# Start-up order, weight ring and staging buffers, pool-weight loading, sample v output and final tile of a four-layer decode/prefill trunk kernel

A Trainium2 kernel in raw Bass for eight cores, reviewed for correctness before it was run.

## The reference

~~~python
import jax, jax.numpy as jnp
from jax import lax
import numpy as np
D_MODEL = 1024
BATCH = 8
SEQ = 2048
DEPTH = 4
DEC_BATCH = 128
DEC_SEQ = 8
PAST_LEN = 16384
PAGE_SIZE = 128
E_MIX = 2 * D_MODEL
HEAD_DIM = 128
W_A = 6 * HEAD_DIM
W_B = 4 * HEAD_DIM
W_C = E_MIX - W_A - W_B
N_HEADS_A = W_A // HEAD_DIM
CHUNK = 128
POOL_WINDOWS = (2, 4, 8, 16)
N_POOL_GROUPS = len(POOL_WINDOWS)
POOL_GW = W_B // N_POOL_GROUPS
POOL_BUF = max(POOL_WINDOWS) - 1
CONV_W = 3
CONV_BUF = CONV_W - 1
EPS = 1e-6
IN_WIDTHS = (W_A, W_A, W_A, W_B, W_B, W_C, W_C, W_C, W_C)
IN_TOTAL = sum(IN_WIDTHS)
IN_SPLITS = tuple(int(s) for s in np.cumsum(IN_WIDTHS)[:-1])
kernel_name = "hymba_style_gmlp_pool_shortconv_decode_step"
def rmsnorm(x, g):
    xf = x.astype(jnp.float32)
    y = xf * lax.rsqrt(jnp.mean(xf * xf, axis=-1, keepdims=True) + EPS) * g.astype(jnp.float32)
    return y.astype(x.dtype)
def chunk_gmlp(u, v, v_g, w_s, b_s):
    bt, L, _ = v.shape
    vn = rmsnorm(v, v_g)
    n_chunks = -(-L // CHUNK)
    pad = n_chunks * CHUNK - L
    vp = jnp.pad(vn, ((0, 0), (0, pad), (0, 0)))
    vp = vp.reshape(bt, n_chunks, CHUNK, N_HEADS_A, HEAD_DIM)
    mask = jnp.tril(jnp.ones((CHUNK, CHUNK), dtype=bool))
    w_m = jnp.where(mask[None], w_s, jnp.zeros_like(w_s))
    s = jnp.einsum('hts,bcshd->bcthd', w_m, vp) + b_s.T[None, None, :, :, None]
    s = s.reshape(bt, n_chunks * CHUNK, W_A)[:, :L]
    return u * s, vn
def pool_mixer(p, buf, start_pos, w_pg, pool_scale):
    bt, L, _ = p.shape
    pp = jnp.concatenate([buf, p], axis=1)
    cs = jnp.cumsum(pp.astype(jnp.float32), axis=1)
    cs0 = jnp.pad(cs, ((0, 0), (1, 0), (0, 0)))
    pos = start_pos + jnp.arange(L, dtype=jnp.int32)
    hi = cs0[:, POOL_BUF + 1:POOL_BUF + 1 + L]
    outs = []
    for gi, w in enumerate(POOL_WINDOWS):
        c0, c1 = gi * POOL_GW, (gi + 1) * POOL_GW
        lo = cs0[:, POOL_BUF + 1 - w:POOL_BUF + 1 - w + L, c0:c1]
        cnt = jnp.minimum(pos + 1, w).astype(jnp.float32)[None, :, None]
        mean = (hi[..., c0:c1] - lo) / cnt
        d = (mean - p[..., c0:c1].astype(jnp.float32)).astype(p.dtype)
        outs.append(jnp.einsum('bld,de->ble', d, w_pg[gi]))
    out = jnp.concatenate(outs, axis=-1) * pool_scale
    return out, pp[:, -POOL_BUF:]
def short_conv(xc, bg, cg, buf, conv_w):
    L = xc.shape[1]
    cx = cg * xc
    cp = jnp.concatenate([buf, cx], axis=1)
    y = conv_w[0] * cp[:, 0:L] + conv_w[1] * cp[:, 1:L + 1] + conv_w[2] * cp[:, 2:L + 2]
    return bg * y, cp[:, -CONV_BUF:]
def trunk_layer(x, pool_buf, conv_buf, start_pos, pre_g, w_in, v_g, w_s, b_s,
                w_pg, pool_scale, conv_w, w_out, post_g):
    h = rmsnorm(x, pre_g)
    proj = jnp.einsum('bld,de->ble', h, w_in)
    u, v, z_a, p, z_b, xc, bg, cg, z_c = jnp.split(proj, IN_SPLITS, axis=-1)
    a_out, vn = chunk_gmlp(u, v, v_g, w_s, b_s)
    b_out, new_pool = pool_mixer(p, pool_buf, start_pos, w_pg, pool_scale)
    c_out, new_conv = short_conv(xc, bg, cg, conv_buf, conv_w)
    mix = jnp.concatenate([a_out * jax.nn.silu(z_a), b_out * jax.nn.silu(z_b),
                           c_out * jax.nn.silu(z_c)], axis=-1)
    out = jnp.einsum('ble,ed->bld', mix, w_out)
    return x + rmsnorm(out, post_g), new_pool, new_conv, vn
def setup_inputs(seed: int = 0) -> dict:
    key = jax.random.key(seed)
    ks = jax.random.split(key, 16)
    f = jnp.float32
    nrm = lambda k, s: jax.random.normal(k, s, dtype=f)
    return {
        "x_prompt": nrm(ks[0], (BATCH, SEQ, D_MODEL)),
        "x_sample": nrm(ks[1], (DEC_BATCH, DEC_SEQ, D_MODEL)),
        "state_pool": nrm(ks[2], (DEPTH, DEC_BATCH, POOL_BUF, W_B)),
        "state_conv": nrm(ks[3], (DEPTH, DEC_BATCH, CONV_BUF, W_C)) * 0.5,
        "pre_norm_g": 1.0 + 0.05 * nrm(ks[4], (DEPTH, D_MODEL)),
        "w_in": nrm(ks[5], (DEPTH, D_MODEL, IN_TOTAL)) * D_MODEL ** -0.5,
        "v_norm_g": 1.0 + 0.05 * nrm(ks[6], (DEPTH, W_A)),
        "w_spatial": nrm(ks[7], (DEPTH, N_HEADS_A, CHUNK, CHUNK)) * CHUNK ** -0.5,
        "b_spatial": 1.0 + 0.1 * nrm(ks[8], (DEPTH, N_HEADS_A, CHUNK)),
        "w_pool_group": nrm(ks[9], (DEPTH, N_POOL_GROUPS, POOL_GW, POOL_GW)) * POOL_GW ** -0.5,
        "pool_scale": 1.0 + 0.1 * nrm(ks[10], (DEPTH, W_B)),
        "conv_w": nrm(ks[11], (DEPTH, CONV_W, W_C)) * CONV_W ** -0.5,
        "w_out": nrm(ks[12], (DEPTH, E_MIX, D_MODEL)) * E_MIX ** -0.5,
        "post_norm_g": 1.0 + 0.05 * nrm(ks[13], (DEPTH, D_MODEL)),
    }
def reference(x_prompt, x_sample, state_pool, state_conv, pre_norm_g, w_in, v_norm_g,
              w_spatial, b_spatial, w_pool_group, pool_scale, conv_w, w_out, post_norm_g):
    hp = x_prompt
    hs = x_sample
    pool_p, conv_p, pool_s, conv_s, v_s = [], [], [], [], []
    zero_pool = jnp.zeros((x_prompt.shape[0], POOL_BUF, W_B), x_prompt.dtype)
    zero_conv = jnp.zeros((x_prompt.shape[0], CONV_BUF, W_C), x_prompt.dtype)
    for l in range(DEPTH):
        params = (pre_norm_g[l], w_in[l], v_norm_g[l], w_spatial[l], b_spatial[l],
                  w_pool_group[l], pool_scale[l], conv_w[l], w_out[l], post_norm_g[l])
        hp, npool, nconv, _ = trunk_layer(hp, zero_pool, zero_conv, 0, *params)
        pool_p.append(npool)
        conv_p.append(nconv)
        hs, npool, nconv, vn = trunk_layer(hs, state_pool[l], state_conv[l], PAST_LEN, *params)
        pool_s.append(npool)
        conv_s.append(nconv)
        v_s.append(vn)
    return (hp, hs, jnp.stack(pool_p), jnp.stack(conv_p), jnp.stack(pool_s),
            jnp.stack(conv_s), jnp.stack(v_s))
~~~

## The kernel before

This version passed the check below.

Parts that the change does not touch are left out, as marked.

~~~python
import numpy as np
from contextlib import ExitStack
import concourse.bass as bass
import concourse.mybir as mybir
from concourse.bass_utils import run_bass_kernel_spmd
F32 = mybir.dt.float32
BF16 = mybir.dt.bfloat16
AF = mybir.ActivationFunctionType
ALU = mybir.AluOpType
DEPTH = 4
D = 1024
SEQ = 2048
NCORE = 8
SB = 16
ST = 8
WA, WB, WC = 768, 512, 768
EIN = 6400
EPS = 1e-6
OFF_U, OFF_V, OFF_ZA, OFF_P, OFF_ZB, OFF_XC, OFF_BG, OFF_CG, OFF_ZC = (
    0, 768, 1536, 2304, 2816, 3328, 4096, 4864, 5632)
POOL_W = (2, 4, 8, 16)
GROUPS = [
    ([0, 1, 2, 3, 4, 5], [(0, 3, False), (3, 3, False)]),
    ([6, 7, 8, 9, 10, 11], [(0, 3, False), (3, 3, False)]),
    ([12, 13, 14, 15, 16], [(0, 2, False), (2, 3, True)]),
]
GT = 6
GTOK = GT * 128
NSLOT = 14
NSCR = 10
NX = 4
NHI = 3
NHO = 2
NT = 17
C32_MASKP = 0
C32_MASKS = 1
C32_N = 2
PH = 16
def _host_consts():
    t = np.arange(128)
    tp = t[:, None]
    tt = t[None, :]
    cb = np.eye(128, dtype=np.float32)
# ... lines 44 to 62 left out
W_ORDER = _w_order()
W_READ = []
# ... lines 65 to 73 left out
class Q:
    def __init__(self, h, sem, is_pe=False):
        self.h = h
        self.sem = sem
        self.count = 0
        self.waited = {}
        self.is_pe = is_pe
class DSem:
    def __init__(self, sem, shared=False):
        self.sem = sem
        self.count = 0
        if shared:
            SHARED[id(sem)] = self
SHARED = {}
def toks_of(rs):
    out = []
    for r in rs:
# ... lines 91 to 93 left out
    return out
def emit(q, fn, reads=(), writes=(), dsem=None, extra=()):
    deps = {}
    def add(tok):
        if tok is None:
            return
# ... lines 100 to 113 left out
    for k, (s, v) in deps.items():
        if q.is_pe and s is q.sem:
            continue
        if q.waited.get(k, 0) >= v:
            continue
        q.h.wait_ge(s, v)
        q.waited[k] = v
    ins = fn(q.h)
    if dsem is not None:
        dsem.count += 16
        ins.then_inc(dsem.sem, 16)
        tok = (dsem.sem, dsem.count)
    else:
        q.count += 1
        ins.then_inc(q.sem, 1)
        tok = (q.sem, q.count)
    for w in writes:
# ... lines 131 to 137 left out
def build_nc():
    nc = bass.Bass("TRN2", target_bir_lowering=False)
    def din(name, shape):
        return nc.dram_tensor(name, list(shape), F32, kind="ExternalInput").ap()
    def dout(name, shape):
        return nc.dram_tensor(name, list(shape), F32, kind="ExternalOutput").ap()
    x_p = din("x_p", [SEQ, D])
    x_s = din("x_s", [128, D])
    sp_in = din("sp_in", [DEPTH, 128, 4 * 15 * SB])
    sc_in = din("sc_in", [DEPTH, 128, 6 * 32])
    pre_g = din("pre_g", [DEPTH, 128, D])
    post_g = din("post_g", [DEPTH, 128, D])
    v_g = din("v_g", [DEPTH, 128, WA])
    w_in = din("w_in", [DEPTH, 128, 8 * EIN])
    w_sp = din("w_sp", [DEPTH, 128, 6 * 128])
    w_sm = din("w_sm", [DEPTH, 128, 6 * 128])
    b_sp = din("b_sp", [DEPTH, 128, 2 * 768])
    w_pg = din("w_pg", [DEPTH, 4, 128, 128])
    pscale_d = din("pscale", [128, DEPTH * 4])
    convw_d = din("convw", [128, DEPTH * 6 * 3])
    w_out = din("w_out", [DEPTH, 128, 16 * D])
    cstb_d = din("cstb", [128, 128])
    cst32_d = din("cst32", [128, C32_N * 128])
    icnt_d = din("icnt", [128, 4 * PH])
    y_p = dout("y_p", [SEQ, D])
    y_s = dout("y_s", [128, D])
    nsp_p = dout("nsp_p", [DEPTH, 128, 4 * PH])
    nsc_p = dout("nsc_p", [DEPTH, 128, 12])
# ... lines 166 to 168 left out
    xd = nc.dram_tensor("xd", [NT, 128, D], F32).ap()
    hd = nc.dram_tensor("hd", [NT, 128, D], BF16).ap()
    with ExitStack() as es:
        E = es.enter_context
        def sb(name, shape, dt):
            return E(nc.sbuf_tensor("sb_" + name, list(shape), dt))
        PE = Q(nc.tensor, E(nc.semaphore("s_pe")), is_pe=True)
        ACT = Q(nc.scalar, E(nc.semaphore("s_act")))
        DVE = Q(nc.vector, E(nc.semaphore("s_dve")))
        POOL = Q(nc.gpsimd, E(nc.semaphore("s_pool")))
        SP = Q(nc.sync, E(nc.semaphore("s_sp")))
        all_dsems = []
        def mk_dsem(name, shared=False):
            d = DSem(E(nc.semaphore(name)), shared)
            all_dsems.append(d)
            return d
        ps = E(nc.psum_tensor("ps", [128, 4096], F32))
# ... lines 186 to 193 left out
        pscale = sb("pscale", [128, DEPTH * 4], F32)
        convw = sb("convw", [128, DEPTH * 6 * 3], F32)
        histc = sb("histc", [128, 6, 32], F32)
        scarry = sb("scarry", [128, 6, 32], F32)
        ccarry = sb("ccarry", [128, 6, 2], F32)
        pbs = sb("pbs", [128, 4, 23 * SB], F32)
        pbuf = sb("pbuf", [128, 4, PH + GTOK], F32)
        pw = sb("pw", [128, 2, PH + GTOK], F32)
        icnt = sb("icnt", [128, 4, PH], F32)
        stats = sb("stats", [128, 8], F32)
        pre_bc = sb("pre_bc", [128, D], F32)
        post_bc = sb("post_bc", [128, D], F32)
        vg_bc = sb("vg_bc", [128, WA], F32)
        b_bc = sb("b_bc", [128, 2, 768], F32)
        xs = sb("xs", [128, NX, D], F32)
        hin = sb("hin", [128, NHI, D], BF16)
        hout = sb("hout", [128, NHO, D], BF16)
        hT = sb("hT", [128, 8, GTOK], BF16)
        mix = sb("mix", [128, 16, GTOK], BF16)
        vn = sb("vn", [128, GT, WA], BF16)
        wout = sb("wout", [128, 16, D], BF16)
        ring = sb("ring", [128, NSLOT * 1024], BF16)
        scr = sb("scr", [128, NSCR, 512], F32)
        R = {n: Res() for n in (
            "c32", "neghalf", "czero", "wmt", "bdt", "wpg", "pscale", "convw", "histc",
            "scarry", "ccarry", "icnt", "pre_bc", "post_bc", "vg_bc", "b_bc", "cid")}
        R_pbs = [Res() for _ in range(4)]
        R_pbuf = [Res() for _ in range(4)]
        R_pw = [Res(), Res()]
        R_xs = [Res() for _ in range(NX)]
        R_hin = [Res() for _ in range(NHI)]
        R_hout = [Res() for _ in range(NHO)]
        R_xd = [Res() for _ in range(NT)]
        R_hd = [Res() for _ in range(NT)]
        R_hT = [Res() for _ in range(GT)]
        R_mix = [[Res() for _ in range(2)] for _ in range(16)]
        R_vn = [Res() for _ in range(GT)]
        R_scr = [Res() for _ in range(NSCR)]
        R_stat = [Res() for _ in range(8)]
        R_wout = [Res() for _ in range(4)]
        d_setup = mk_dsem("d_setup", True)
        d_setup_sw = mk_dsem("d_setup_sw", True)
        d_cid = mk_dsem("d_cid")
        d_xs = [mk_dsem(f"d_xs{j}") for j in range(NX)]
        d_hT = [mk_dsem(f"d_hT{j}") for j in range(GT)]
        d_hout = [mk_dsem(f"d_hout{j}") for j in range(NHO)]
        d_par = {n: mk_dsem("d_" + n) for n in ("pre", "post", "vg", "b", "pbs", "histc")}
        d_pw = [mk_dsem(f"d_pw{j}") for j in range(2)]
        d_vs = mk_dsem("d_vs")
        d_nsp = mk_dsem("d_nsp", True)
        d_nsc = mk_dsem("d_nsc", True)
        d_wout = [mk_dsem(f"d_wout{i}") for i in range(4)]
        d_ring = [mk_dsem(f"d_r{i}") for i in range(16)]
        st_bank = [0]
        def alloc_banks(n=1):
            p = st_bank[0]
            if n == 2 and p % 2 == 1:
# ... lines 251 to 255 left out
        st_scr = [0]
        def alloc_scr(n=1):
            p = st_scr[0]
            if p + n > NSCR:
# ... lines 260 to 262 left out
        st_stat = [0]
        def alloc_stat():
            p = st_stat[0]
            st_stat[0] = (p + 1) % 8
            return p
        def bank(b, n=512):
            return ps[:, 512 * b:512 * b + n]
        slot_res = [Res() for _ in range(NSLOT)]
# ... lines 271 to 275 left out
        def ring_try_alloc():
# ... lines 277 to 293 left out
            ring_state["pos"] = pos + n
            idx = ring_state["n"]
            ring_state["n"] += 1
            ds = d_ring[idx % 16]
            prev_tok = (ds.sem, ds.count) if ds.count > 0 else None
            ncols = item["ncols"]
            view = ring[:, pos * 1024:pos * 1024 + 8 * ncols].rearrange("p (k e) -> p k e", k=8)
            a.ap = view
            src = w_in[item["l"]][:, 8 * item["r0"]:8 * (item["r0"] + ncols)]
            flat = ring[:, pos * 1024:pos * 1024 + 8 * ncols]
            emit(POOL, lambda g: g.dma_start(out=flat, in_=src), writes=a.res, dsem=ds,
                 extra=[prev_tok] if prev_tok else [])
            return True
        def pump():
            while ring_try_alloc():
                pass
        def release(a):
            for s in a.slots:
                slot_owner[s] = None
            pump()
        def need(a):
            guard = 0
            while not hasattr(a, "slots"):
                assert ring_try_alloc(), "weight ring deadlock (increase NSLOT)"
                guard += 1
                assert guard < 100
# ... lines 320 to 322 left out
        for (g, l) in pass_list:
# ... lines 324 to 328 left out
            wsched[(g, l)] = d
        def act(out, in_, func, reads, writes, scale=1.0, accum=None):
            kw = {}
            if accum is not None:
                kw["accum_out"] = accum
            return emit(ACT, lambda a: a.activation(out=out, in_=in_, func=func, scale=scale, **kw),
                        reads=reads, writes=writes)
        def dve_tt(out, in0, in1, op, reads, writes):
            return emit(DVE, lambda v: v.tensor_tensor(out=out, in0=in0, in1=in1, op=op),
                        reads=reads, writes=writes)
        def dve_stt(out, in0, scalar, in1, op0, op1, reads, writes):
            return emit(DVE, lambda v: v.scalar_tensor_tensor(out=out, in0=in0, scalar=scalar, in1=in1,
                                                              op0=op0, op1=op1),
                        reads=reads, writes=writes)
        def dve_copy(out, in_, reads, writes):
            return emit(DVE, lambda v: v.tensor_copy(out, in_), reads=reads, writes=writes)
        def rstd_from(si):
            col = stats[:, si:si + 1]
            emit(POOL, lambda g: g.tensor_scalar(out=col, in0=col, scalar1=EPS, scalar2=None, op0=ALU.add),
# ... lines 348 to 350 left out
            return col
        st_rot = {"xs": 0, "hin": 0, "hout": 0}
        def rot(name, n):
            p = st_rot[name]
            st_rot[name] = (p + 1) % n
            return p
        def setup_loads():
            emit(SP, lambda s_: s_.dma_start(out=c32[:].rearrange("p a b -> p (a b)"), in_=cst32_d),
                 writes=[R["c32"]], dsem=d_setup)
            emit(SP, lambda s_: s_.dma_start(out=pscale[:], in_=pscale_d), writes=[R["pscale"]], dsem=d_setup)
            emit(SP, lambda s_: s_.dma_start(out=convw[:], in_=convw_d), writes=[R["convw"]], dsem=d_setup)
            emit(SP, lambda s_: s_.dma_start(out=icnt[:].rearrange("p a b -> p (a b)"), in_=icnt_d),
                 writes=[R["icnt"]], dsem=d_setup)
        def setup_pool():
            emit(POOL, lambda g_: g_.dma_start(out=cstb[:], in_=cstb_d), writes=[R["cid"]], dsem=d_cid)
            emit(POOL, lambda g_: g_.memset(neghalf[:], -0.5), writes=[R["neghalf"]])
            emit(POOL, lambda g_: g_.memset(czero[:], 0.0), writes=[R["czero"]])
            for gi in range(4):
                emit(DVE, lambda v_, gi=gi: v_.memset(pbuf[:, gi, 0:PH], 0.0), writes=[R_pbuf[gi]])
        def warm_up():
            act(stats[:, 0:1], czero[:, 0:1], AF.Square, reads=[R["czero"]], writes=[R_stat[0]])
            emit(DVE, lambda v_: v_.memset(mix[:, 0, 0:512], 0.0), writes=R_mix[0])
            def fill(pe):
                for _ in range(24):
                    ins = pe.matmul(bank(7), lhsT=mix[:, 0, 0:128], rhs=mix[:, 0, 0:512], start=True, stop=True)
                return ins
            emit(PE, fill, reads=R_mix[0], writes=[bank_res[7]])
        def setup_wpg():
            emit(POOL, lambda g_: g_.dma_start(out=wpg[:], in_=w_pg.rearrange("l g d e -> d (l g) e")),
                 writes=[R["wpg"]], dsem=d_setup_sw)
        def stage_spatial(src, i):
            emit(SP, lambda q: q.dma_start(out=pw[:, i, 0:768], in_=src), writes=[R_pw[i]], dsem=d_pw[i])
        def mask_spatial(dst, dname, i, mask):
            dve_tt(dst[:], pw[:, i, 0:768].rearrange("p (a b) -> p a b", a=6),
                   c32[:, mask, :].unsqueeze(1).to_broadcast([128, 6, 128]), ALU.mult,
                   reads=[R_pw[i], R["c32"]], writes=[R[dname]])
        def load_sample_layer(l):
            emit(SP, lambda q: q.dma_start(out=pbs[:, :, 0:15 * SB],
                                           in_=sp_in[l].rearrange("p (g t) -> p g t", g=4)),
                 writes=R_pbs, dsem=d_par["pbs"])
            emit(SP, lambda q: q.dma_start(out=histc[:].rearrange("p c k -> p (c k)"), in_=sc_in[l]),
                 writes=[R["histc"]], dsem=d_par["histc"])
        def load_pre(l, q=SP):
            emit(q, lambda q: q.dma_start(out=pre_bc[:], in_=pre_g[l]), writes=[R["pre_bc"]], dsem=d_par["pre"])
        def load_post(l):
            emit(SP, lambda q: q.dma_start(out=post_bc[:], in_=post_g[l]), writes=[R["post_bc"]], dsem=d_par["post"])
        def load_vg(l):
            emit(SP, lambda q: q.dma_start(out=vg_bc[:], in_=v_g[l]), writes=[R["vg_bc"]], dsem=d_par["vg"])
        def load_b(l):
            emit(SP, lambda q: q.dma_start(out=b_bc[:].rearrange("p a b -> p (a b)"), in_=b_sp[l]),
                 writes=[R["b_bc"]], dsem=d_par["b"])
        def wout_piece(l, k):
            src = w_out[l].rearrange("p (k d) -> p k d", k=16)
            q4 = k // 4
            ex = toks_of([R_wout[q4]]) if k % 4 == 0 else []
            emit(POOL, lambda q: q.dma_start(out=wout[:, k, :], in_=src[:, k, :]), dsem=d_wout[q4], extra=ex)
            if k % 4 == 3:
                R_wout[q4].w = (d_wout[q4].sem, d_wout[q4].count)
                R_wout[q4].r = {}
        def load_x(l, t, q=SP):
            s = rot("xs", NX)
            if l == 0:
# ... lines 413 to 419 left out
        def load_hT(j, t):
            emit(SP, lambda q: q.dma_start_transpose(out=hT[:, :, j * 128:(j + 1) * 128], in_=hd[t]),
                 reads=[R_hd[t]], writes=[R_hT[j]], dsem=d_hT[j])
        def norm_rows(s, dst, R_dst):
            si = alloc_stat()
            ju = alloc_scr()
# ... lines 426 to 430 left out
        def norm_to_hd(s, t):
            o = rot("hout", NHO)
            norm_rows(s, hout[:, o, :], R_hout[o])
            emit(SP, lambda q: q.dma_start(out=hd[t], in_=hout[:, o, :]), reads=[R_hout[o]], writes=[R_hd[t]],
                 dsem=d_hout[o])
        def t_job(j, s):
            b = alloc_banks()
            pb = bank(b).bitcast(BF16)
            def tr(pe):
                for k in range(8):
                    ins = pe.transpose(out=pb[:, k * 128:(k + 1) * 128], in_=hin[:, s, k * 128:(k + 1) * 128],
# ... lines 442 to 446 left out
        def v_job(g, l, j):
# ... lines 448 to 450 left out
            W = wsched[(g, l)]
            is_s = (t == 16)
            b = alloc_banks(2)
            def vjob(pe):
                for (c0, n, bo) in ((0, 512, 0), (512, 256, 1)):
                    for k in range(8):
                        ins = pe.matmul(ps[:, 512 * (b + bo):512 * (b + bo) + n],
                                        lhsT=hT[:, k, j * 128:(j + 1) * 128],
                                        rhs=W[f"v{bo}"].ap[:, k, 0:n], start=(k == 0), stop=(k == 7))
                return ins
            emit(PE, vjob, reads=[R_hT[j]] + W["v0"].res + W["v1"].res, writes=[bank_res[b], bank_res[b + 1]])
            vps = ps[:, 512 * b:512 * b + WA]
            si = alloc_stat()
            ju = alloc_scr()
            act(scr[:, ju, :].bitcast(BF16)[:, 0:WA], vps, AF.Square, reads=[bank_res[b], bank_res[b + 1]],
                writes=[R_scr[ju], R_stat[si]], scale=float(WA) ** -0.5, accum=stats[:, si:si + 1])
            rs = rstd_from(si)
            if is_s:
                sv = alloc_scr(2)
                R_sv = [R_scr[sv], R_scr[sv + 1]]
                stg = scr[:, sv:sv + 2, :].rearrange("p a b -> p (a b)")[:, 0:WA]
                dve_stt(stg, vps, rs, vg_bc[:], ALU.mult, ALU.mult,
                        reads=[bank_res[b], bank_res[b + 1], R_stat[si], R["vg_bc"]], writes=R_sv)
                emit(SP, lambda q: q.dma_start(out=vs_o[l], in_=stg), reads=R_sv, dsem=d_vs)
                dve_copy(vn[:, j, :], stg, reads=R_sv, writes=[R_vn[j]])
            else:
                dve_stt(vn[:, j, :], vps, rs, vg_bc[:], ALU.mult, ALU.mult,
                        reads=[bank_res[b], bank_res[b + 1], R_stat[si], R["vg_bc"]], writes=[R_vn[j]])
        def in_job(b, wa, sts_i):
            j0, n, _ = sts_i
            N = n * 128
            def f(pe):
                for k in range(8):
                    ins = pe.matmul(bank(b, N), lhsT=wa.ap[:, k, :], rhs=hT[:, k, j0 * 128:j0 * 128 + N],
                                    start=(k == 0), stop=(k == 7))
                return ins
            emit(PE, f, reads=[R_hT[j0 + jj] for jj in range(n)] + wa.res, writes=[bank_res[b]])
        def np_of(sts_i):
            j0, n, is_s = sts_i
            return (n - 1 if is_s else n) * 128
        def p_job(g, l, gi, si_):
            sti = GROUPS[g][1][si_]
            j0, n, is_s = sti
            b = alloc_banks()
            in_job(b, need(wsched[(g, l)][("p", gi)]), sti)
            Np = np_of(sti)
            act(pbuf[:, gi, PH + j0 * 128:PH + j0 * 128 + Np], bank(b, Np), AF.Copy,
                reads=[bank_res[b]], writes=[R_pbuf[gi]])
            if is_s:
                act(pbs[:, gi, 15 * SB:23 * SB], ps[:, 512 * b + Np:512 * b + Np + 128], AF.Copy,
                    reads=[bank_res[b]], writes=[R_pbs[gi]])
        later = []
        def later_pop(n):
            for _ in range(min(n, len(later))):
                later.pop(0)()
        def window_ops(src, n0, n, step, w, R_src):
            cur, R_cur, off, k = src, R_src, 0, 1
            buf = 0
# ... lines 509 to 519 left out
            return cur[:, n0 - off:n0 - off + n], R_cur
        def pool_vec(g, l, gi):
            tiles, sts = GROUPS[g]
            w = POOL_W[gi]
# ... lines 524 to 545 left out
        def zb_job(g, l, gi, si_):
            sti = GROUPS[g][1][si_]
            N = sti[1] * 128
            b = alloc_banks()
            in_job(b, need(wsched[(g, l)][("zb", gi)]), sti)
            gz = alloc_scr()
            act(scr[:, gz, 0:N], bank(b, N), AF.Silu, reads=[bank_res[b]], writes=[R_scr[gz]])
            return gz
        def wpg_job(g, l, gi, si_, gz):
            j0, n, _ = GROUPS[g][1][si_]
            N = n * 128
            b = alloc_banks()
            dv = mix[:, 6 + gi, j0 * 128:j0 * 128 + N]
            emit(PE, lambda pe: pe.matmul(bank(b, N), lhsT=wpg[:, l * 4 + gi, :], rhs=dv, start=True, stop=True),
                 reads=[R_mix[6 + gi][si_], R["wpg"]], writes=[bank_res[b]])
            dve_stt(dv, bank(b, N), pscale[:, l * 4 + gi:l * 4 + gi + 1], scr[:, gz, 0:N], ALU.mult, ALU.mult,
                    reads=[bank_res[b], R_scr[gz], R["pscale"]], writes=[R_mix[6 + gi][si_]])
        def pool_state_out(l):
            emit(SP, lambda q: q.dma_start(
                out=nsp_p[l].rearrange("p (a b) -> p a b", a=4), in_=pbuf[:, :, 512:512 + PH]),
                 reads=R_pbuf, dsem=d_nsp)
            emit(SP, lambda q: q.dma_start(out=nsp_s[l].rearrange("p (g t) -> p g t", g=4),
                                           in_=pbs[:, :, 8 * SB:23 * SB]),
                 reads=R_pbs, dsem=d_nsp)
        def out_job(g, l, j, s):
            tiles, sts = GROUPS[g]
            t = tiles[j]
            si_ = 0 if j < sts[1][0] else 1
            b = alloc_banks(2)
            def ojob(pe):
                for half in range(2):
                    for k in range(16):
# ... lines 578 to 589 left out
            def post():
                tm = alloc_scr(2)
                tmap = scr[:, tm:tm + 2, :].rearrange("p a b -> p (a b)")
                dve_stt(tmap, ops_, rs, post_bc[:], ALU.mult, ALU.mult,
                        reads=[bank_res[b], bank_res[b + 1], R_stat[si], R["post_bc"]],
                        writes=[R_scr[tm], R_scr[tm + 1]])
                dve_tt(xs[:, s, :], xs[:, s, :], tmap, ALU.add,
                       reads=[R_xs[s], R_scr[tm], R_scr[tm + 1]], writes=[R_xs[s]])
                if l == DEPTH - 1:
                    dst = y_s if t == 16 else y_p[t * 128:(t + 1) * 128, :]
                    emit(SP, lambda q: q.dma_start(out=dst, in_=xs[:, s, :]), reads=[R_xs[s]], dsem=d_xs[s])
                else:
                    emit(SP, lambda q: q.dma_start(out=xd[t], in_=xs[:, s, :]), reads=[R_xs[s]],
                         writes=[R_xd[t]], dsem=d_xs[s])
            return post
        def conv_state_out(l):
            emit(SP, lambda q: q.dma_start(out=nsc_p[l], in_=ccarry[:].rearrange("p a b -> p (a b)")),
                 reads=[R["ccarry"]], dsem=d_nsc)
            emit(SP, lambda q: q.dma_start(out=nsc_s[l], in_=scarry[:].rearrange("p a b -> p (a b)")),
                 reads=[R["scarry"]], dsem=d_nsc)
        def pool_phase(g, l, order, hook):
            nst = len(GROUPS[g][1])
            done = [0] * 4
            for i, (gi, si_) in enumerate(order):
                p_job(g, l, gi, si_)
                done[gi] += 1
                if done[gi] == nst:
# ... lines 617 to 619 left out
        def v_phase(g, l, hook):
            W = wsched[(g, l)]
# ... lines 622 to 628 left out
        def a_phase(g, l, hook):
            W = wsched[(g, l)]
            sts = GROUPS[g][1]
            for h in range(6):
# ... lines 633 to 635 left out
                for si_, sti in enumerate(sts):
                    j0, n, is_s = sti
                    N = n * 128
# ... lines 639 to 650 left out
                for si_, (j0, n, is_s) in enumerate(sts):
                    N = n * 128
                    npr = n - 1 if is_s else n
                    b = alloc_banks()
                    def sjob(pe, b=b, j0=j0, n=n, npr=npr):
                        for jj in range(n):
                            o = ps[:, 512 * b + jj * 128:512 * b + (jj + 1) * 128]
# ... lines 658 to 665 left out
                    for (c0, m, k) in ((0, npr, 0), (npr, n - npr, 1)):
                        if m == 0:
                            continue
                        bv = b_bc[:, k, h * 128:(h + 1) * 128]
                        o_ = scr[:, sm, c0 * 128:(c0 + m) * 128]
                        i_ = ps[:, 512 * b + c0 * 128:512 * b + (c0 + m) * 128]
                        if m > 1:
                            bv = bv.unsqueeze(1).to_broadcast([128, m, 128])
                            o_ = o_.rearrange("p (n t) -> p n t", n=m)
                            i_ = i_.rearrange("p (n t) -> p n t", n=m)
                        dve_tt(o_, i_, bv, ALU.add, reads=[bank_res[b], R["b_bc"]], writes=[R_scr[sm]])
                    dve_tt(mix[:, h, j0 * 128:j0 * 128 + N], scr[:, sm, 0:N], scr[:, t1, 0:N], ALU.mult,
                           reads=[R_scr[sm], R_scr[t1]], writes=[R_mix[h][si_]])
                later_pop(4 if g == 2 else 2)
                if h < 4:
                    if h == 3:
                        later_pop(len(later))
                    gzs = [zb_job(g, l, h, si_) for si_ in range(len(sts))]
                    release(W[("zb", h)])
                    for si_ in range(len(sts)):
                        wpg_job(g, l, h, si_, gzs[si_])
                hook(h)
        def c_phase(g, l, hook):
            W = wsched[(g, l)]
            sts = GROUPS[g][1]
            for c in range(6):
                wzc = need(W[("zc", c)])
# ... lines 693 to 697 left out
                for si_, sti in enumerate(sts):
                    j0, n, is_s = sti
                    N = n * 128
# ... lines 701 to 757 left out
                release(wbg)
                hook(c)
        def run_pass(pi):
            g, l = pass_list[pi]
            tiles, sts = GROUPS[g]
            nt = len(tiles)
            last = pi == len(pass_list) - 1
            nxt = None if last else pass_list[pi + 1]
            ntiles = [] if last else GROUPS[nxt[0]][0]
            gmaj = [(gi, si_) for gi in range(4) for si_ in range(2)]
            xq = []
            if pi == 0:
                load_pre(0, ACT)
                sl = [load_x(0, 0), load_x(0, 1)]
                sl += [load_x(0, 2, ACT), load_x(0, 3)]
                def after_x(k):
                    POOL.h.wait_ge(d_xs[k].sem, 16)
                    POOL.waited[id(d_xs[k].sem)] = 16
                warm_up()
                after_x(0)
                ring_try_alloc()
                norm_rows(sl[0], hin[:, 0, :], R_hin[0])
                after_x(1)
                ring_try_alloc()
                norm_rows(sl[1], hin[:, 1, :], R_hin[1])
                sl.append(load_x(0, 4))
                t_job(0, 0)
                after_x(2)
                ring_try_alloc()
                ring_try_alloc()
                norm_rows(sl[2], hin[:, 2, :], R_hin[2])
                sl.append(load_x(0, 5))
                t_job(1, 1)
                after_x(3)
                pump()
                setup_loads()
                load_vg(0)
                t_job(2, 2)
                def hook(i):
                    if i < 3:
                        norm_rows(sl[3 + i], hin[:, i, :], R_hin[i])
                    if i >= 1 and i < 4:
                        t_job(2 + i, i - 1)
                    later_pop(2 if i > 4 else 0)
                pool_phase(g, l, [(gi, si_) for si_ in range(2) for gi in range(4)], hook)
                setup_wpg()
                w32 = mix[:, 10:12, :].rearrange("p k t -> p (k t)").bitcast(F32)
                R_w32 = R_mix[10] + R_mix[11]
                emit(SP, lambda q: q.dma_start(out=w32, in_=w_sp[0]), writes=R_w32, dsem=d_pw[1])
                load_b(0)
            else:
                def hook(i):
                    if i == 2:
                        while carry_over:
                            carry_over.pop(0)()
                    elif i > 2:
                        later_pop(2 if g == 2 else 1)
                pool_phase(g, l, gmaj, hook)
            wo = list(range(16)) if g == 0 else []
            init_t = list(GROUPS[pi + 1][0]) if pi < 2 else []
            init_s = []
            def init_load():
                if init_t:
                    t = init_t.pop(0)
                    init_s.append((load_x(0, t), t))
            if pi == 1:
                load_pre(0)
            def hook(j):
                if wo:
                    wout_piece(l, wo.pop(0))
                if j >= 3 or nt - j <= 3:
                    init_load()
                later_pop(2 if g == 2 else 1)
                if pi == 0 and j == 4:
                    dve_tt(wmt[:], w32.rearrange("p (a b) -> p a b", a=6),
                           c32[:, C32_MASKP, :].unsqueeze(1).to_broadcast([128, 6, 128]), ALU.mult,
                           reads=R_w32 + [R["c32"]], writes=[R["wmt"]])
            v_phase(g, l, hook)
            if g == 0:
                load_post(l)
            def hook(h):
                if g == 2 and h == 3:
                    pool_state_out(l)
                if wo:
                    wout_piece(l, wo.pop(0))
                if init_s:
                    norm_to_hd(*init_s.pop(0))
                    init_load()
            a_phase(g, l, hook)
            def hook(c):
                if wo:
                    wout_piece(l, wo.pop(0))
                if c == 1 and (g == 0 or pi == 1) and l + 1 < DEPTH:
                    load_pre(l + 1)
                if c == 0 and g == 2 and l + 1 < DEPTH:
                    load_vg(l + 1)
                    load_b(l + 1)
                if c == 0 and g == 1:
                    load_sample_layer(l)
                if c == 4:
                    for k in range(3):
                        xq.append(load_x(l, tiles[k]))
            c_phase(g, l, hook)
            if g == 2:
                conv_state_out(l)
            stage = None
            if g == 1:
                stage_spatial(w_sm[l], 0)
                stage = lambda: mask_spatial(bdt, "bdt", 0, C32_MASKS)
            elif g == 2 and l + 1 < DEPTH:
                stage_spatial(w_sp[l + 1], 1)
                stage = lambda: mask_spatial(wmt, "wmt", 1, C32_MASKP)
            for k, t in enumerate(ntiles):
                load_hT(k, t)
            norm_l = l + 1 < DEPTH
            pend_norm = []
            for j in range(nt):
                post = out_job(g, l, j, xq[j])
                while pend_norm:
                    pend_norm.pop(0)()
                post()
                if norm_l:
                    pend_norm.append(lambda s=xq[j], t=tiles[j]: norm_to_hd(s, t))
                if j + 3 < nt:
                    xq.append(load_x(l, tiles[j + 3]))
                if j == 2 and stage is not None:
                    stage()
            carry_over.extend(pend_norm)
# ... lines 886 to 889 left out
        for dsm in all_dsems:
            if dsm.count:
                nc.sync.wait_ge(dsm.sem, dsm.count)
    return nc
_CACHE = {}
def kernel(x_prompt, x_sample, state_pool, state_conv, pre_norm_g, w_in, v_norm_g,
# ... lines 896 to 912 left out
    convw = np.ascontiguousarray(
        conv_w.reshape(DEPTH, 3, 6, 128).transpose(3, 0, 2, 1).reshape(128, DEPTH * 6 * 3))
    win_k = w_in.reshape(DEPTH, 8, 128, EIN).transpose(0, 2, 1, 3)
    win_r = np.ascontiguousarray(np.concatenate(
        [win_k[:, :, :, c0:c0 + n].reshape(DEPTH, 128, 8 * n) for _, c0, n in W_ORDER], axis=2))
    wout_r = np.ascontiguousarray(
        w_out.reshape(DEPTH, 16, 128, D).transpose(0, 2, 1, 3).reshape(DEPTH, 128, 16 * D))
    wsp_t = np.ascontiguousarray(w_spatial.transpose(0, 3, 1, 2).reshape(DEPTH, 128, 6 * 128))
    wsm_t = np.ascontiguousarray(np.repeat(np.repeat(
        w_spatial[:, :, :ST, :ST].transpose(0, 3, 1, 2), SB, axis=1), SB, axis=3).reshape(DEPTH, 128, 6 * 128))
    sc_t = state_conv.reshape(DEPTH, NCORE, SB, 2, 6, 128).transpose(1, 0, 5, 4, 3, 2)
    sp_t = state_pool.reshape(DEPTH, NCORE, SB, 15, 4, 128).transpose(1, 0, 5, 4, 3, 2)
    in_maps = []
    for b in range(NCORE):
        in_maps.append({
            "x_p": x_prompt[b],
            "x_s": np.ascontiguousarray(x_sample[SB * b:SB * (b + 1)].transpose(1, 0, 2).reshape(128, D)),
            "sp_in": np.ascontiguousarray(sp_t[b].reshape(DEPTH, 128, 4 * 15 * SB)),
            "sc_in": np.ascontiguousarray(sc_t[b].reshape(DEPTH, 128, 6 * 32)),
            "pre_g": pre_b, "post_g": post_b, "v_g": vg_b,
            "w_in": win_r, "w_sp": wsp_t, "w_sm": wsm_t, "b_sp": b_sp, "w_pg": w_pool_group,
            "pscale": pscale, "convw": convw, "w_out": wout_r,
            "cstb": cstb, "cst32": cst32, "icnt": icnt,
        })
    res = run_bass_kernel_spmd(nc, in_maps, core_ids=list(range(NCORE)))
    rs = res.results
    y_p = np.stack([rs[b]["y_p"] for b in range(NCORE)], axis=0)
    y_s = np.concatenate([rs[b]["y_s"].reshape(ST, SB, D).transpose(1, 0, 2) for b in range(NCORE)], axis=0)
    nsp_p = np.stack([rs[b]["nsp_p"].reshape(DEPTH, 128, 4, PH)[:, :, :, 1:].transpose(0, 3, 2, 1)
                      .reshape(DEPTH, 15, WB) for b in range(NCORE)], axis=1)
    nsc_p = np.stack([rs[b]["nsc_p"].reshape(DEPTH, 128, 6, 2).transpose(0, 3, 2, 1).reshape(DEPTH, 2, WC)
                      for b in range(NCORE)], axis=1)
    nsp_s = np.concatenate([rs[b]["nsp_s"].reshape(DEPTH, 128, 4, 15, SB).transpose(0, 4, 3, 2, 1)
# ... lines 946 to 955 left out
~~~

## The change

The change shortens the start and the tail of the kernel. The weight ring grows to 17 slots, paid for by placing the start-up buffer `hin` in mix rows that are not yet in use. The first pass is rescheduled so that loads, norms, transposes and first projections overlap, with filler matmuls keeping TensorE busy, and the first wide weights arrive in 1024-column pieces. Pool weights come pre-transposed in two loads, the sample v output goes through its own staging tile on ScalarE and GpSimd, and the last output tile is processed and stored in halves.

~~~diff
--- before.py
+++ after.py
@@ -25,9 +25,9 @@
     ([12, 13, 14, 15, 16], [(0, 2, False), (2, 3, True)]),
 ]
 GT = 6
 GTOK = GT * 128
-NSLOT = 14
+NSLOT = 17
 NSCR = 10
 NX = 4
 NHI = 3
 NHO = 2
@@ -151,9 +151,9 @@
     w_in = din("w_in", [DEPTH, 128, 8 * EIN])
     w_sp = din("w_sp", [DEPTH, 128, 6 * 128])
     w_sm = din("w_sm", [DEPTH, 128, 6 * 128])
     b_sp = din("b_sp", [DEPTH, 128, 2 * 768])
-    w_pg = din("w_pg", [DEPTH, 4, 128, 128])
+    w_pg = din("w_pg", [128, DEPTH * 4 * 128])
     pscale_d = din("pscale", [128, DEPTH * 4])
     convw_d = din("convw", [128, DEPTH * 6 * 3])
     w_out = din("w_out", [DEPTH, 128, 16 * D])
     cstb_d = din("cstb", [128, 128])
@@ -203,21 +203,22 @@
         stats = sb("stats", [128, 8], F32)
         pre_bc = sb("pre_bc", [128, D], F32)
         post_bc = sb("post_bc", [128, D], F32)
         vg_bc = sb("vg_bc", [128, WA], F32)
+        vstage = sb("vstage", [128, WA], F32)
         b_bc = sb("b_bc", [128, 2, 768], F32)
         xs = sb("xs", [128, NX, D], F32)
-        hin = sb("hin", [128, NHI, D], BF16)
         hout = sb("hout", [128, NHO, D], BF16)
         hT = sb("hT", [128, 8, GTOK], BF16)
         mix = sb("mix", [128, 16, GTOK], BF16)
+        hin = mix[:, 12:16, :].rearrange("p k t -> p (k t)").rearrange("p (s d) -> p s d", s=NHI)
         vn = sb("vn", [128, GT, WA], BF16)
         wout = sb("wout", [128, 16, D], BF16)
         ring = sb("ring", [128, NSLOT * 1024], BF16)
         scr = sb("scr", [128, NSCR, 512], F32)
         R = {n: Res() for n in (
-            "c32", "neghalf", "czero", "wmt", "bdt", "wpg", "pscale", "convw", "histc",
-            "scarry", "ccarry", "icnt", "pre_bc", "post_bc", "vg_bc", "b_bc", "cid")}
+            "c32", "neghalf", "czero", "wmt", "bdt", "wpg", "wpg1", "pscale", "convw", "histc",
+            "scarry", "ccarry", "icnt", "vstage", "pre_bc", "post_bc", "vg_bc", "b_bc", "cid")}
         R_pbs = [Res() for _ in range(4)]
         R_pbuf = [Res() for _ in range(4)]
         R_pw = [Res(), Res()]
         R_xs = [Res() for _ in range(NX)]
@@ -231,9 +232,11 @@
         R_scr = [Res() for _ in range(NSCR)]
         R_stat = [Res() for _ in range(8)]
         R_wout = [Res() for _ in range(4)]
         d_setup = mk_dsem("d_setup", True)
-        d_setup_sw = mk_dsem("d_setup_sw", True)
+        d_wpg = [mk_dsem(f"d_wpg{i}") for i in range(2)]
+        d_icnt = mk_dsem("d_icnt")
+        d_last = [mk_dsem(f"d_last{i}") for i in range(2)]
         d_cid = mk_dsem("d_cid")
         d_xs = [mk_dsem(f"d_xs{j}") for j in range(NX)]
         d_hT = [mk_dsem(f"d_hT{j}") for j in range(GT)]
         d_hout = [mk_dsem(f"d_hout{j}") for j in range(NHO)]
@@ -300,10 +303,17 @@
             view = ring[:, pos * 1024:pos * 1024 + 8 * ncols].rearrange("p (k e) -> p k e", k=8)
             a.ap = view
             src = w_in[item["l"]][:, 8 * item["r0"]:8 * (item["r0"] + ncols)]
             flat = ring[:, pos * 1024:pos * 1024 + 8 * ncols]
-            emit(POOL, lambda g: g.dma_start(out=flat, in_=src), writes=a.res, dsem=ds,
-                 extra=[prev_tok] if prev_tok else [])
+            if idx < len(W_READ) and ncols > 128:
+                for c_ in range(0, 8 * ncols, 1024):
+                    emit(POOL, lambda g, c_=c_: g.dma_start(out=flat[:, c_:c_ + 1024], in_=src[:, c_:c_ + 1024]),
+                         dsem=ds)
+                for r_ in a.res:
+                    r_.w = (ds.sem, ds.count)
+            else:
+                emit(POOL, lambda g: g.dma_start(out=flat, in_=src), writes=a.res, dsem=ds,
+                     extra=[prev_tok] if prev_tok else [])
             return True
         def pump():
             while ring_try_alloc():
                 pass
@@ -358,10 +368,8 @@
             emit(SP, lambda s_: s_.dma_start(out=c32[:].rearrange("p a b -> p (a b)"), in_=cst32_d),
                  writes=[R["c32"]], dsem=d_setup)
             emit(SP, lambda s_: s_.dma_start(out=pscale[:], in_=pscale_d), writes=[R["pscale"]], dsem=d_setup)
             emit(SP, lambda s_: s_.dma_start(out=convw[:], in_=convw_d), writes=[R["convw"]], dsem=d_setup)
-            emit(SP, lambda s_: s_.dma_start(out=icnt[:].rearrange("p a b -> p (a b)"), in_=icnt_d),
-                 writes=[R["icnt"]], dsem=d_setup)
         def setup_pool():
             emit(POOL, lambda g_: g_.dma_start(out=cstb[:], in_=cstb_d), writes=[R["cid"]], dsem=d_cid)
             emit(POOL, lambda g_: g_.memset(neghalf[:], -0.5), writes=[R["neghalf"]])
             emit(POOL, lambda g_: g_.memset(czero[:], 0.0), writes=[R["czero"]])
@@ -369,16 +377,19 @@
                 emit(DVE, lambda v_, gi=gi: v_.memset(pbuf[:, gi, 0:PH], 0.0), writes=[R_pbuf[gi]])
         def warm_up():
             act(stats[:, 0:1], czero[:, 0:1], AF.Square, reads=[R["czero"]], writes=[R_stat[0]])
             emit(DVE, lambda v_: v_.memset(mix[:, 0, 0:512], 0.0), writes=R_mix[0])
+            fill_pe(24)
+        def fill_pe(k):
             def fill(pe):
-                for _ in range(24):
+                for _ in range(k):
                     ins = pe.matmul(bank(7), lhsT=mix[:, 0, 0:128], rhs=mix[:, 0, 0:512], start=True, stop=True)
                 return ins
             emit(PE, fill, reads=R_mix[0], writes=[bank_res[7]])
-        def setup_wpg():
-            emit(POOL, lambda g_: g_.dma_start(out=wpg[:], in_=w_pg.rearrange("l g d e -> d (l g) e")),
-                 writes=[R["wpg"]], dsem=d_setup_sw)
+        def load_wpg(l0, l1, ds):
+            emit(POOL, lambda g_: g_.dma_start(out=wpg[:, 4 * l0:4 * l1, :].rearrange("p a b -> p (a b)"),
+                                               in_=w_pg[:, 512 * l0:512 * l1]),
+                 writes=[R["wpg" if l0 == 0 else "wpg1"]], dsem=ds)
         def stage_spatial(src, i):
             emit(SP, lambda q: q.dma_start(out=pw[:, i, 0:768], in_=src), writes=[R_pw[i]], dsem=d_pw[i])
         def mask_spatial(dst, dname, i, mask):
             dve_tt(dst[:], pw[:, i, 0:768].rearrange("p (a b) -> p a b", a=6),
@@ -464,19 +475,21 @@
             ju = alloc_scr()
             act(scr[:, ju, :].bitcast(BF16)[:, 0:WA], vps, AF.Square, reads=[bank_res[b], bank_res[b + 1]],
                 writes=[R_scr[ju], R_stat[si]], scale=float(WA) ** -0.5, accum=stats[:, si:si + 1])
             rs = rstd_from(si)
+            R_sv = []
             if is_s:
-                sv = alloc_scr(2)
-                R_sv = [R_scr[sv], R_scr[sv + 1]]
-                stg = scr[:, sv:sv + 2, :].rearrange("p a b -> p (a b)")[:, 0:WA]
-                dve_stt(stg, vps, rs, vg_bc[:], ALU.mult, ALU.mult,
-                        reads=[bank_res[b], bank_res[b + 1], R_stat[si], R["vg_bc"]], writes=R_sv)
+                stg = vstage[:]
+                R_sv = [R["vstage"]]
+                act(stg, vps, AF.Copy, reads=[bank_res[b], bank_res[b + 1]], writes=R_sv)
+            dve_stt(vn[:, j, :], vps, rs, vg_bc[:], ALU.mult, ALU.mult,
+                    reads=[bank_res[b], bank_res[b + 1], R_stat[si], R["vg_bc"]] + R_sv, writes=[R_vn[j]])
+            if is_s:
+                emit(POOL, lambda q: q.tensor_scalar(out=stg, in0=stg, scalar1=rs, scalar2=None, op0=ALU.mult),
+                     reads=R_sv + [R_stat[si]], writes=R_sv)
+                emit(POOL, lambda q: q.tensor_tensor(out=stg, in0=stg, in1=vg_bc[:], op=ALU.mult),
+                     reads=R_sv + [R["vg_bc"]], writes=R_sv)
                 emit(SP, lambda q: q.dma_start(out=vs_o[l], in_=stg), reads=R_sv, dsem=d_vs)
-                dve_copy(vn[:, j, :], stg, reads=R_sv, writes=[R_vn[j]])
-            else:
-                dve_stt(vn[:, j, :], vps, rs, vg_bc[:], ALU.mult, ALU.mult,
-                        reads=[bank_res[b], bank_res[b + 1], R_stat[si], R["vg_bc"]], writes=[R_vn[j]])
         def in_job(b, wa, sts_i):
             j0, n, _ = sts_i
             N = n * 128
             def f(pe):
@@ -488,12 +501,16 @@
         def np_of(sts_i):
             j0, n, is_s = sts_i
             return (n - 1 if is_s else n) * 128
         def p_job(g, l, gi, si_):
+            p_evict(g, gi, si_, p_matmul(g, l, gi, si_))
+        def p_matmul(g, l, gi, si_):
+            b = alloc_banks()
+            in_job(b, need(wsched[(g, l)][("p", gi)]), GROUPS[g][1][si_])
+            return b
+        def p_evict(g, gi, si_, b):
             sti = GROUPS[g][1][si_]
             j0, n, is_s = sti
-            b = alloc_banks()
-            in_job(b, need(wsched[(g, l)][("p", gi)]), sti)
             Np = np_of(sti)
             act(pbuf[:, gi, PH + j0 * 128:PH + j0 * 128 + Np], bank(b, Np), AF.Copy,
                 reads=[bank_res[b]], writes=[R_pbuf[gi]])
             if is_s:
@@ -556,9 +573,9 @@
             N = n * 128
             b = alloc_banks()
             dv = mix[:, 6 + gi, j0 * 128:j0 * 128 + N]
             emit(PE, lambda pe: pe.matmul(bank(b, N), lhsT=wpg[:, l * 4 + gi, :], rhs=dv, start=True, stop=True),
-                 reads=[R_mix[6 + gi][si_], R["wpg"]], writes=[bank_res[b]])
+                 reads=[R_mix[6 + gi][si_], R["wpg" if l == 0 else "wpg1"]], writes=[bank_res[b]])
             dve_stt(dv, bank(b, N), pscale[:, l * 4 + gi:l * 4 + gi + 1], scr[:, gz, 0:N], ALU.mult, ALU.mult,
                     reads=[bank_res[b], R_scr[gz], R["pscale"]], writes=[R_mix[6 + gi][si_]])
         def pool_state_out(l):
             emit(SP, lambda q: q.dma_start(
@@ -601,8 +618,42 @@
                 else:
                     emit(SP, lambda q: q.dma_start(out=xd[t], in_=xs[:, s, :]), reads=[R_xs[s]],
                          writes=[R_xd[t]], dsem=d_xs[s])
             return post
+        def out_last(g, l, j, s):
+            tiles, sts = GROUPS[g]
+            t = tiles[j]
+            si_ = 0 if j < sts[1][0] else 1
+            b = alloc_banks(2)
+            sa = [alloc_stat(), alloc_stat()]
+            ju = alloc_scr()
+            tm = alloc_scr(2)
+            for half in range(2):
+                def ojob(pe, half=half):
+                    for k in range(16):
+                        ins = pe.matmul(bank(b + half), lhsT=mix[:, k, j * 128:(j + 1) * 128],
+                                        rhs=wout[:, k, half * 512:(half + 1) * 512],
+                                        start=(k == 0), stop=(k == 15))
+                    return ins
+                emit(PE, ojob, reads=[R_mix[k][si_] for k in range(16)] + R_wout, writes=[bank_res[b + half]])
+                act(scr[:, ju, :].bitcast(BF16)[:, 0:512], bank(b + half), AF.Square, reads=[bank_res[b + half]],
+                    writes=[R_scr[ju], R_stat[sa[half]]], scale=float(D) ** -0.5,
+                    accum=stats[:, sa[half]:sa[half] + 1])
+                dve_tt(scr[:, tm + half, :], bank(b + half), post_bc[:, half * 512:(half + 1) * 512], ALU.mult,
+                       reads=[bank_res[b + half], R_stat[sa[half]], R["post_bc"]], writes=[R_scr[tm + half]])
+            c0 = stats[:, sa[0]:sa[0] + 1]
+            c1 = stats[:, sa[1]:sa[1] + 1]
+            emit(POOL, lambda q: q.tensor_tensor(out=c1, in0=c1, in1=c0, op=ALU.add),
+                 reads=[R_stat[x] for x in sa], writes=[R_stat[sa[1]]])
+            rs = rstd_from(sa[1])
+            dst = y_s if t == 16 else y_p[t * 128:(t + 1) * 128, :]
+            R_half = [Res(), Res()]
+            for half in range(2):
+                c = slice(half * 512, (half + 1) * 512)
+                dve_stt(xs[:, s, c], scr[:, tm + half, :], rs, xs[:, s, c], ALU.mult, ALU.add,
+                        reads=[R_xs[s], R_scr[tm + half], R_stat[sa[1]]], writes=[R_half[half]])
+                emit(SP if half == 0 else ACT, lambda q, c=c: q.dma_start(out=dst[:, c], in_=xs[:, s, c]),
+                     reads=[R_half[half]], dsem=d_last[half])
         def conv_state_out(l):
             emit(SP, lambda q: q.dma_start(out=nsc_p[l], in_=ccarry[:].rearrange("p a b -> p (a b)")),
                  reads=[R["ccarry"]], dsem=d_nsc)
             emit(SP, lambda q: q.dma_start(out=nsc_s[l], in_=scarry[:].rearrange("p a b -> p (a b)")),
@@ -675,9 +726,9 @@
                             i_ = i_.rearrange("p (n t) -> p n t", n=m)
                         dve_tt(o_, i_, bv, ALU.add, reads=[bank_res[b], R["b_bc"]], writes=[R_scr[sm]])
                     dve_tt(mix[:, h, j0 * 128:j0 * 128 + N], scr[:, sm, 0:N], scr[:, t1, 0:N], ALU.mult,
                            reads=[R_scr[sm], R_scr[t1]], writes=[R_mix[h][si_]])
-                later_pop(4 if g == 2 else 2)
+                later_pop(2 if h == 0 else 3)
                 if h < 4:
                     if h == 3:
                         later_pop(len(later))
                     gzs = [zb_job(g, l, h, si_) for si_ in range(len(sts))]
@@ -766,42 +817,64 @@
             ntiles = [] if last else GROUPS[nxt[0]][0]
             gmaj = [(gi, si_) for gi in range(4) for si_ in range(2)]
             xq = []
             if pi == 0:
-                load_pre(0, ACT)
-                sl = [load_x(0, 0), load_x(0, 1)]
-                sl += [load_x(0, 2, ACT), load_x(0, 3)]
-                def after_x(k):
-                    POOL.h.wait_ge(d_xs[k].sem, 16)
-                    POOL.waited[id(d_xs[k].sem)] = 16
+                W0 = wsched[(g, l)]
+                emit(SP, lambda s_: s_.dma_start(out=icnt[:].rearrange("p a b -> p (a b)"), in_=icnt_d),
+                     writes=[R["icnt"]], dsem=d_icnt)
+                sl = [load_x(0, 0)]
+                load_pre(0)
+                sl += [load_x(0, 1), load_x(0, 2), load_x(0, 3)]
+                def nr(k):
+                    norm_rows(sl[k], hin[:, k % NHI, :], R_hin[k % NHI])
+                def tj(k, n):
+                    t_job(k, k % NHI)
+                    if n:
+                        fill_pe(n)
+                def pj(gi, si_):
+                    p_job(g, l, gi, si_)
+                for _ in range(2):
+                    ring_try_alloc()
                 warm_up()
-                after_x(0)
+                nr(0)
+                nr(1)
+                for _ in range(2):
+                    ring_try_alloc()
+                sl.append(load_x(0, 4))
+                tj(0, 8)
+                nr(2)
+                load_wpg(0, 1, d_wpg[0])
                 ring_try_alloc()
-                norm_rows(sl[0], hin[:, 0, :], R_hin[0])
-                after_x(1)
+                sl.append(load_x(0, 5))
+                tj(1, 5)
+                nr(3)
                 ring_try_alloc()
-                norm_rows(sl[1], hin[:, 1, :], R_hin[1])
-                sl.append(load_x(0, 4))
-                t_job(0, 0)
-                after_x(2)
-                ring_try_alloc()
-                ring_try_alloc()
-                norm_rows(sl[2], hin[:, 2, :], R_hin[2])
-                sl.append(load_x(0, 5))
-                t_job(1, 1)
-                after_x(3)
+                tj(2, 4)
+                load_vg(0)
+                pb_ = {}
+                nr(4)
+                pb_[0] = p_matmul(g, l, 0, 0)
+                tj(3, 0)
+                nr(5)
                 pump()
+                pb_[1] = p_matmul(g, l, 1, 0)
+                p_evict(g, 0, 0, pb_[0])
+                tj(4, 0)
+                pb_[2] = p_matmul(g, l, 2, 0)
+                p_evict(g, 1, 0, pb_[1])
+                pb_[3] = p_matmul(g, l, 3, 0)
+                tj(5, 0)
+                p_evict(g, 2, 0, pb_[2])
+                p_evict(g, 3, 0, pb_[3])
+                for gi in range(4):
+                    pj(gi, 1)
+                    release(wsched[(g, l)][("p", gi)])
+                    pool_vec(g, l, gi)
+                    later_pop(2 if gi else 0)
+                v1 = W0["v1"].res[0].w
+                SP.h.wait_ge(*v1)
+                SP.waited[id(v1[0])] = v1[1]
                 setup_loads()
-                load_vg(0)
-                t_job(2, 2)
-                def hook(i):
-                    if i < 3:
-                        norm_rows(sl[3 + i], hin[:, i, :], R_hin[i])
-                    if i >= 1 and i < 4:
-                        t_job(2 + i, i - 1)
-                    later_pop(2 if i > 4 else 0)
-                pool_phase(g, l, [(gi, si_) for si_ in range(2) for gi in range(4)], hook)
-                setup_wpg()
                 w32 = mix[:, 10:12, :].rearrange("p k t -> p (k t)").bitcast(F32)
                 R_w32 = R_mix[10] + R_mix[11]
                 emit(SP, lambda q: q.dma_start(out=w32, in_=w_sp[0]), writes=R_w32, dsem=d_pw[1])
                 load_b(0)
@@ -821,10 +894,11 @@
                     t = init_t.pop(0)
                     init_s.append((load_x(0, t), t))
             if pi == 1:
                 load_pre(0)
+                load_wpg(1, DEPTH, d_wpg[1])
             def hook(j):
-                if wo:
+                if wo and (pi > 0 or j >= 2):
                     wout_piece(l, wo.pop(0))
                 if j >= 3 or nt - j <= 3:
                     init_load()
                 later_pop(2 if g == 2 else 1)
@@ -844,10 +918,11 @@
                     norm_to_hd(*init_s.pop(0))
                     init_load()
             a_phase(g, l, hook)
             def hook(c):
-                if wo:
-                    wout_piece(l, wo.pop(0))
+                for _ in range(2 if pi == 0 else 1):
+                    if wo:
+                        wout_piece(l, wo.pop(0))
                 if c == 1 and (g == 0 or pi == 1) and l + 1 < DEPTH:
                     load_pre(l + 1)
                 if c == 0 and g == 2 and l + 1 < DEPTH:
                     load_vg(l + 1)
@@ -871,8 +946,11 @@
                 load_hT(k, t)
             norm_l = l + 1 < DEPTH
             pend_norm = []
             for j in range(nt):
+                if last and j == nt - 1:
+                    out_last(g, l, j, xq[j])
+                    break
                 post = out_job(g, l, j, xq[j])
                 while pend_norm:
                     pend_norm.pop(0)()
                 post()
@@ -921,17 +999,18 @@
     wsm_t = np.ascontiguousarray(np.repeat(np.repeat(
         w_spatial[:, :, :ST, :ST].transpose(0, 3, 1, 2), SB, axis=1), SB, axis=3).reshape(DEPTH, 128, 6 * 128))
     sc_t = state_conv.reshape(DEPTH, NCORE, SB, 2, 6, 128).transpose(1, 0, 5, 4, 3, 2)
     sp_t = state_pool.reshape(DEPTH, NCORE, SB, 15, 4, 128).transpose(1, 0, 5, 4, 3, 2)
+    wpg_t = np.ascontiguousarray(w_pool_group.transpose(2, 0, 1, 3).reshape(128, DEPTH * 4 * 128))
     in_maps = []
     for b in range(NCORE):
         in_maps.append({
             "x_p": x_prompt[b],
             "x_s": np.ascontiguousarray(x_sample[SB * b:SB * (b + 1)].transpose(1, 0, 2).reshape(128, D)),
             "sp_in": np.ascontiguousarray(sp_t[b].reshape(DEPTH, 128, 4 * 15 * SB)),
             "sc_in": np.ascontiguousarray(sc_t[b].reshape(DEPTH, 128, 6 * 32)),
             "pre_g": pre_b, "post_g": post_b, "v_g": vg_b,
-            "w_in": win_r, "w_sp": wsp_t, "w_sm": wsm_t, "b_sp": b_sp, "w_pg": w_pool_group,
+            "w_in": win_r, "w_sp": wsp_t, "w_sm": wsm_t, "b_sp": b_sp, "w_pg": wpg_t,
             "pscale": pscale, "convw": convw, "w_out": wout_r,
             "cstb": cstb, "cst32": cst32, "icnt": icnt,
         })
     res = run_bass_kernel_spmd(nc, in_maps, core_ids=list(range(NCORE)))
~~~

## The check

The check is the build for the chip, then a run in the instruction-level simulator with its race detector on. The run must end, and the outputs must be finite and agree with the reference within bounds. The ways it can end:

A. it passes
B. a data race: two accesses to the same memory (SBUF, PSUM or DRAM) that nothing orders, a PSUM bank conflict among them
C. a semaphore race: a wait that different increments can meet, or an increment or clear that is not ordered with a wait and can change what the wait sees
D. deadlock or hang: instructions wait on each other for ever, whether the build finds the cycle, the simulator stops, or the run times out
E. NaN or inf turns up in an output or on the way
F. wrong values: finite, but they differ from the reference by more than the check allows
G. a read of memory that was never written or still holds another tile's data, or an access out of bounds
H. the build refuses the kernel: no space, an operand or instruction that the hardware rules do not allow, or a check of the builder such as low-precision accumulation
I. the chip stops the program with an error

## The review, before the run

**Space.** Ring +6144 B, `vstage` +3072 B, separate `hin` −6144 B, so the net is +3072 B per partition. Summing the visible tiles and estimating the hidden constants gives about 210,490 B. The limit, from the Trainium skill's SBUF page, is about 208 KiB = 212,992 B. It fits with roughly 2.5 KB left.

**`hin` over `mix[:, 12:16, :]`.** 4·768 = 3·1024, so the view is exact. `R_hin` and `R_mix[12..15]` are separate, so nothing tracks the overlap. `hin` is used only in pass 0, and its last reader is `tj(5, 0)` on PE. Rows 12 to 15 are next written in `c_phase`. By then the evicting engines have waited on PE counts from later matmuls, and PE completes in order. `w32` uses rows 10 and 11, which do not overlap. Safe.

**`hin` and `xs` rotation.** `nr(3)`, `nr(4)` and `nr(5)` each follow the `tj` that read their slot. `load_x(0, 4)` and `load_x(0, 5)` follow `nr(0)` and `nr(1)`.

**PSUM in start-up.**
- The tj and p matmuls take banks 0, 1, 2, then 3, 4, 5, 6, 7, 0, 1.
- Fillers write bank 7 only up to `tj(2, 4)`. Bank 7 is first allocated to `pb_[2]`, after that.
- Bank 0 is reused for `pb_[3]` after tile 0's evacuation was emitted, and `bank_res` orders the two.
- si 0 needs hT 0 to 2, and all three are emitted before `pb_[0]`.

**Split weight DMAs.** Only v0 (4 pieces) and v1 (2 pieces) exceed 128 columns in the first pass. They are items 4 and 5, in slots 4–7 and 8–9, on first use of both slots and semaphores, so the missing `writes` and `prev_tok` cost nothing. Readers wait for 64 and 32, which need every piece. The manual `SP.h.wait_ge(*v1)` refers to a DMA emitted earlier; six `ring_try_alloc` calls reach v1.

**17 slots, 16 semaphores.** Item i+16 waits for item i through `prev_tok` before it increments, so no wait is ambiguous. Every wait names an instruction emitted earlier, so no cycle forms. At v0 and v1 the v phase itself needs only six slots plus wrap waste.

**Setup loads.** `icnt` moved ahead of `pool_vec` with its own semaphore. c32, pscale and convw are first read in the v, a and c phases, after `setup_loads()`.

**Pool weights.** The host transpose gives [d, l, g, e], which matches `wpg[:, l * 4 + gi, :]`. Layer 0 waits on `wpg`. Later layers wait on `wpg1`, loaded in pass 1.

**wout.** Pass 0 pops 4 + 6 + 6 by c = 2, so all 16 pieces are emitted before any `out_job`.

**v output.** ScalarE copies PSUM to `vstage`. DVE reads the banks only afterwards because of `+ R_sv`, so there is no bank conflict. GpSimd touches SBUF only. The next layer's copy waits for the `d_vs` store.

**`out_last`.** Two Square sums with scale D^-0.5 add up to the mean. DVE follows ACT on each bank through `R_stat`. The halves of `xs` are disjoint, each store waits on its `R_half`, and `d_last` is in the final drain.

**Least trusted: `later_pop(2 if h == 0 else 3)`.** `wpg_job` for head h needs the deferred pool work for gi = h emitted first, and the flush comes only at h == 3.
- For g = 2, pops before h = 0, 1, 2 fall from 24/28/32 to 10+10+2 = 22, then 25, then 28.
- If each window step is one item, prompt plus sample give 2, 4 and 6 steps. With about four finishing items per group, the totals needed are 6, 14 and 24. Five per group gives 27, still within 28.
- The earlier g < 2 budget of 17 at h = 2 limits the prompt side to three finishing items.
- Groups 0 and 1 only gain pops.

The body of `pool_vec` is not shown, so this is bounded rather than proved. A shortfall would give stale rows and wrong values.

Chances: A 78, B 5, C 2, D 2, E 1, F 6, G 2, H 4, I 0.
Forecast: A

## The result

The version passed the check. It also gave the right result on a Trainium2 chip.

## Why

No run with a part left out is shown, so the code has to carry the reasons. The version passed in the simulator with the race detector on, and gave the right result on the chip.

**`hin` inside `mix`.** The view over `mix[:, 12:16, :]` has 4·768 = 3·1024 columns, so three slots fill it exactly. `R_hin` and `R_mix[12]` to `R_mix[15]` know nothing of each other. Only the pass with `pi == 0` uses `hin`, and its last reader is `tj(5, 0)` on TensorE. A write to rows 12 to 15 comes after the evacuation of later matmuls, and the Trainium skill's TensorE page says matmuls complete in program order. A slip would be to write those rows before `tj(5, 0)`, or to give `hin` rows 10 and 11, which the `w32` load writes without waiting on TensorE. No tracked dependency would then stop the overwrite.

**Space.** The visible tiles, with the constants sized from their uses, take about 210.5 KB of about 212,800 bytes per partition. With a separate `hin` of 6144 bytes the sum would be about 216.6 KB, which does not fit.

**Split weight loads.** The pieces are emitted without `writes` and without `prev_tok`. That is sound here because these slots and semaphores are used for the first time. `idx < len(W_READ) and ncols > 128` selects v0 and v1, since every other weight is a stationary operand of at most 128 columns. All pieces of an item share one semaphore, and `r_.w = (ds.sem, ds.count)` is set after the loop, so readers wait for 64 and 32. A token taken after the first piece would let the matmul start on unfinished weights.

**PSUM read by two engines.** In `v_job` ScalarE copies the banks to `vstage` and VectorE reads the same banks. The entry `+ R_sv` in the VectorE reads makes it wait for the copy. In `out_last`, `R_stat[sa[half]]` among the reads of the `dve_tt` does the same, although that instruction uses no statistic. Dropping either entry leaves two engines reading one bank with no order visible in the shown lines.

**`vstage` across layers.** The store lists `reads=R_sv` with `d_vs`, so the next layer's ScalarE copy waits for it. GpSimd touches only SBUF there.

**Pool weights.** The host transpose `(2, 0, 1, 3)` yields [d, l, g, e], which matches `wpg[:, l * 4 + gi, :]`. Later layers wait on `wpg1`. Had they kept waiting on `wpg`, the load made in the pass with `pi == 1` would have had no tracked reader.

**Last tile.** The two sums of squares, each with `scale=float(D) ** -0.5`, add up to the mean over 1024 columns before `rstd_from`. Each store waits on its own `R_half`, and `d_last` is in `all_dsems`, so the final drain covers both.

**`later_pop(2 if h == 0 else 3)`.** For g == 2 the pops allowed before the `wpg_job` of heads 0, 1 and 2 are 10+10+2 = 22, then 25, then 28; they were 24, 28 and 32. The flush at `h == 3` covers the last head. Too few pops would let a `wpg_job` read rows not yet written by the pool work. That the result is right indicates that 22, 25 and 28 were enough; the number of deferred items cannot be counted from the lines shown.

Most of the bodies of `norm_rows`, `pool_vec`, `c_phase` and the core of `emit` are left out. The evidence does not settle how much slack remains in the pop budget or in the ring.

## On a chip

In this case the chip run was also right. The check counts a PSUM bank conflict as a data race; on the chip, the Trainium skill's PSUM page says that two engines in one bank and quadrant at the same time, even two readers, raise an error, and that such readers mostly get wrong data. Here the entries `+ R_sv` and `R_stat[sa[half]]` in the code order the two engines on the banks they share. How often the chip run was repeated is not shown.

## The review in hindsight

The forecast was right. The deciding steps were those that looked for ordering where the tracker cannot see it: the `hin` alias, closed by "its last reader is `tj(5, 0)` on PE" together with in-order completion, and the missing `writes` on the split loads, closed by "on first use of both slots and semaphores". The observation "DVE reads the banks only afterwards because of `+ R_sv`" found an extra dependency that carries no data and orders the two readers of the bank. "Every wait names an instruction emitted earlier, so no cycle forms" disposed of a cycle of semaphore waits for all queues at once; it does not cover the ring's own allocation assert.

The pop budget was worked out in numbers and labelled "bounded rather than proved", which is what the lines allow. Its supposed item counts per group remain guesses, and the pass does not confirm them one by one. The `hin` argument also supposes how `c_phase` writes rows 12 to 15, which is not printed; the result agrees with it.

## What to carry to other kernels

When a buffer is placed inside another under its own dependency record, find the last reader of the old use and the first writer of the new one, and name what orders them. When a load is split, check that the token readers wait on counts every piece, and that any wait left out was for a slot and semaphore not used before. When two engines read one PSUM bank, look for an entry in the read list that orders them even if no data passes. When the pace of deferred work is lowered, recount what must be done before each consumer.
